# A change to a kernel

A Trainium2 kernel in raw Bass. Each change is traced through the code before it is run; then its result is given, and at the end why.

## The inputs

From the reference program:

~~~python
D_MODEL = 2048
BATCH = 1
SEQ = 256
DEPTH = 1
DEC_BATCH = 8
DEC_SEQ = 4
PAST_LEN = 2048
PAGE_SIZE = 128
SSM_EXPAND = 2
D_INNER = SSM_EXPAND * D_MODEL
HEAD_DIM = 64
SSM_HEADS = D_INNER // HEAD_DIM
N_GROUPS = 8
HEADS_PER_GROUP = SSM_HEADS // N_GROUPS
D_STATE = 128
CONV_WIDTH = 4
CONV_DIM = D_INNER + 2 * N_GROUPS * D_STATE
CHUNK = 128
S5_WIDTH = D_MODEL
S5_GROUP = 16
S5_GROUPS = S5_WIDTH // S5_GROUP
S5_STATE = 64
D_FF = ((8 * D_MODEL // 3 + 255) // 256) * 256
EPS = 1e-6
OFF_XBC = D_INNER
OFF_DT = OFF_XBC + CONV_DIM
OFF_U = OFF_DT + SSM_HEADS
OFF_GA = OFF_U + S5_WIDTH
OFF_GB = OFF_GA + D_MODEL
IN_DIM = OFF_GB + D_MODEL
kernel_name = 'hybrid_ssd_s5_gated_decoder_step'
~~~

The reference program's inputs, by name, type and shape:

~~~text
x_prompt: float32 [1, 256, 2048]
x_sample: float32 [8, 4, 2048]
state_ssm: float32 [1, 8, 64, 64, 128]
state_conv: float32 [1, 8, 3, 6144]
state_s5_re: float32 [1, 8, 128, 64]
state_s5_im: float32 [1, 8, 128, 64]
norm_mix_pre: float32 [1, 2048]
norm_mix_post: float32 [1, 2048]
norm_ffn_pre: float32 [1, 2048]
norm_ffn_post: float32 [1, 2048]
w_in: float32 [1, 2048, 16448]
conv_w: float32 [1, 4, 6144]
conv_b: float32 [1, 6144]
dt_bias: float32 [1, 64]
a_log: float32 [1, 64]
d_ssm: float32 [1, 64]
norm_ssm: float32 [1, 4096]
w_ssm_out: float32 [1, 4096, 2048]
s5_lambda_re: float32 [1, 128, 64]
s5_lambda_im: float32 [1, 128, 64]
s5_log_dt: float32 [1, 128]
s5_b_re: float32 [1, 128, 64, 16]
s5_b_im: float32 [1, 128, 64, 16]
s5_c_re: float32 [1, 128, 16, 64]
s5_c_im: float32 [1, 128, 16, 64]
s5_d: float32 [1, 2048]
w_glu: float32 [1, 2048, 4096]
w_out: float32 [1, 2048, 2048]
w_ffn_up: float32 [1, 2048, 11264]
w_ffn_down: float32 [1, 5632, 2048]
~~~

## The kernel

This version passes the check below. Parts that the changes do not touch are left out, as marked.

~~~python
from contextlib import ExitStack
import numpy as np
import concourse.bass as bass
from concourse import mybir
F32 = mybir.dt.float32
F32R = mybir.dt.float32r
ALU = mybir.AluOpType
ACT = mybir.ActivationFunctionType
ds = bass.ds
P = 128
D_MODEL = 2048
SEQ = 256
DB = 8
DL = 4
# ... lines 15 to 18 left out
HEADS = D_INNER // HD
NG = 8
HG = HEADS // NG
NS = 128
# ... lines 23 to 26 left out
S5C = 16
# ... lines 28 to 30 left out
OFF_B = OFF_XBC + D_INNER
# ... lines 32 to 35 left out
KT = D_MODEL // P
# ... lines 37 to 42 left out
PAIRS = S5G // 2
NK = T // DL
PB = 8
# ... lines 46 to 62 left out
assert C_TAIL == 240 and C_END == 692
U_ORDER = (0, 4, 1, 5, 2, 6, 3, 7)
# ... lines 65 to 71 left out
IN0 = 12
SCAN0 = IN0 + 16
T0 = SCAN0 + 5
OUT0 = SCAN0 + 31
# ... lines 76 to 84 left out
SHARED = {
# ... lines 86 to 109 left out
    'r_product': ('conv_tapped', 144), 'r_copied': ('conv_in_ready', 48), 't_product': ('conv_rows', 48),
# ... lines 111 to 132 left out
def build(nc, a, o):
# ... lines 134 to 140 left out
    acs_dram = nc.dram_tensor("acs_scratch", (HEADS, T), F32, kind="Internal").ap()
    eac_dram = nc.dram_tensor("eac_scratch", (HEADS, T - P), F32, kind="Internal").ap()
    mix_dram = nc.dram_tensor("mix_scratch", (P, 3, KT, T), F32, kind="Internal").ap()
    outer_dram = nc.dram_tensor("outer_scratch", (DB * DL, 4, 512 + NS), F32, kind="Internal").ap()
    u_dram = nc.dram_tensor("u_scratch", (D_MODEL, DL * NK), F32, kind="Internal").ap()
    y5_dram = nc.dram_tensor("y5_scratch", (D_MODEL, DL * NK), F32, kind="Internal").ap()
    base = 16576
    top = nc.sbuf_usable_end
    used = {}
    def sb(name, shape, dt, at):
        n = 4
        for s in shape[1:]:
            n *= s
        end = (at + n + 31) // 32 * 32
        assert end <= top, (name, end, top)
        used[name] = (at, end)
        return nc.alloc_sbuf_tensor_at(name, list(shape), dt, offset=at), end
# ... lines 158 to 166 left out
    cm, at = sb("cm", [P, DB, 32], F32, at)
# ... lines 168 to 176 left out
    sst, at = sb("sst", [P, T], F32, at)
# ... lines 178 to 203 left out
    xws, _ = sb("xws", [64, 512], F32R, used["xw"][0] + 2 * 2048)
    bst, _ = sb("bst", [64, NS], F32R, used["btok"][0] + 2 * 4 * NS)
# ... lines 206 to 212 left out
    bdx, _ = sb("bdx", [32, DB, HEADS], F32, used["yb"][0])
# ... lines 214 to 224 left out
    x_sq, _ = sb("x_sq", [P, D_MODEL], F32, h_at)
# ... lines 226 to 232 left out
    assert at <= used["xc"][0]
    x_at = used["xc"][0]
    u2, _ = sb("u2", [P, PAIRS, NK], F32, x_at)
    bbt, _ = sb("bbt", [P, 3, PAIRS, S5C], F32, x_at)
    uo, _ = sb("uo", [P, 2, T], F32, used["u2"][1] - 2 * T * 4)
    assert used["uo"][0] >= used["zs"][0] and used["uo"][1] <= used["zs"][0] + 4 * T * 4
    tt5, at = sb("tt5", [P, DL, PAIRS, S5C], F32, used["u2"][1])
    gs5 = tt5[:, 0]
    bb5, _ = sb("bb5", [P, 2, PAIRS, S5C], F32, used["xdt"][0])
    assert used["bb5"][0] >= used["tt5"][0] + 4 * PAIRS * S5C and used["bb5"][1] <= used["xws"][0]
    ct5, at = sb("ct5", [P, 2, PAIRS, S5C], F32, at)
    pq5, at = sb("pq5", [P, 2, DL - 1, PAIRS], F32, at)
    gth, _ = sb("gth", [P, 2, T], F32, used["tm5"][1])
    st5, at = sb("st5", [P, 72, 2, PAIRS], F32, top // 128 * 128 - 72 * 2 * PAIRS * 4)
    assert used["st5"][0] >= used["pq5"][1] and used["pq5"][1] >= used["abc"][0]
    assert used["gth"][1] <= used["en5"][0]
    assert used["st5"][0] + 64 * 2 * PAIRS * 4 >= used["h0"][0]
    pr5, at = sb("pr5", [P, 14, PAIRS], F32, used["craw"][0])
    assert at <= used["hist"][0]
    scr5, _ = sb("scr5", [P, 2, 2 * PAIRS], F32, used["cm"][0])
    rt5, _ = sb("rt5", [P, 2, P], F32, used["cm"][0])
    po5, at = sb("po5", [P, 2, DL, PAIRS], F32, used["tokv"][0])
    a4t, at = sb("a4t", [P, 2, 2, PAIRS], F32, at)
    assert at <= used["tokv"][1]
    lam, at = sb("lam", [P, 3, PAIRS], F32, used["po5"][1] + 2 * PAIRS * 4)
    assert at <= used["tokv"][1]
    dd5, _ = sb("dd5", [P, PAIRS, S5C], F32, used["bb5"][0])
    tbd, _ = sb("tbd", [P, 2, PB, 64], F32, used["pw5"][0])
    fin5, at = sb("fin5", [P, 2, 9, PAIRS], F32, used["ct5"][0])
    tmf, at = sb("tmf", [P, 9, PAIRS], F32, at)
    assert at <= used["ct5"][1]
    yt5, _ = sb("yt5", [P, KT, T], F32, used["u2"][0])
    gsq, at = sb("gsq", [P, 2, T], F32, used["tt5"][0])
    gar, at = sb("gar", [P, 2, T], F32, at)
    assert at <= used["tt5"][1]
# ... lines 268 to 276 left out
    assert at <= used["mg_hi"][0]
    x1F, _ = sb("x1F", [P, KT, T], F32, used["v_hi"][0])
# ... lines 279 to 283 left out
    assert at <= free_at
    fsq, at = sb("fsq", [P, 2, T], F32, used["tokv"][0])
    assert at <= used["tokv"][1]
    with ExitStack() as ctx:
# ... lines 288 to 294 left out
        def sem(name):
            name, _ = SHARED.get(name, (name, 0))
            if name not in sems:
                sems[name] = ctx.enter_context(nc.semaphore(name))
            return sems[name]
# ... lines 300 to 306 left out
        def reach(name, v):
            return sem(name), v + SHARED.get(name, (name, 0))[1]
        def wait(eng, name, v):
            if not isinstance(v, int) or v > 0:
                eng.wait_ge(*reach(name, v))
# ... lines 312 to 316 left out
        def front(i):
            return (s2, s3) if i % 2 == 0 else (s0, s1)
        def back(i):
            return front(i + 1)
# ... lines 321 to 332 left out
        def _(sp):
# ... lines 334 to 336 left out
            def load(c, q, slot, src, n=1024, two=False):
                if not isinstance(c, int) or c >= RING:
                    sp.wait_ge(lo_ready, c - (RING - 1))
                dst = raw[:, slot, 0:n]
                if two:
                    dst = dst.rearrange("p (t s n) -> p t s n", t=n // 256, s=2)
                    halves = [(dst[:, :, k, :], src[:, :, k, :]) for k in range(2)]
                else:
                    dst = dst.rearrange("p (t n) -> p t n", n=src.shape[-1])
                    halves = [(dst[:, 0:2], src[:, 0:2]), (dst[:, 2:], src[:, 2:])]
# ... lines 347 to 352 left out
            def conv_history(n):
                wait(sp, "conv_in_ready", n * 6)
# ... lines 355 to 358 left out
            def acs_load(n, k):
                v = abc[:, 2 * k:2 * k + 2, :].rearrange("p h t -> p (h t)")
                src = acs_dram.rearrange("(g h) t -> g (h t)", g=NG)[ds(n, 1), 2 * k * T:(2 * k + 2) * T]
                sp.dma_start(v, src.to_broadcast([P, 2 * T])).then_inc(sem("acs_landed"), 16)
            def decay_load(n):
                src = eac_dram.rearrange("(g i h) t -> h g i t", g=NG, h=2)
                for h in range(2):
                    sp.dma_start(ee[64 * h:64 * h + 64, :, :],
                                 src[h, ds(n, 1), :, :].to_broadcast([64, 4, T - P])).then_inc(sem("decay_landed"), 16)
            def side_dmas(t, g, ssd, conv):
                if ssd and t == 3:
                    conv_store(g)
                if ssd and t == 4:
                    if not (isinstance(g, int) and g == 0):
                        wait(sp, "off2_added", g)
# ... lines 374 to 390 left out
            def group_chunk(t, g):
                j, kc, n = (t - 8) // 4, (t - 8) % 4, g + 1
                c, q = chunk_at(g, t), quarter(g, t)
                if j == 0:
                    src = w_in[kc * 512:(kc + 1) * 512, OFF_B:OFF_B + 2 * NG * NS].rearrange(
                        "(t p) (s n) -> p t s n", p=P, s=2)[:, :, :, ds(n * P, P)]
                    load(c, q, t % 4, src, two=True)
# ... lines 398 to 400 left out
            def g2_chunk(t, c, q, m):
                src = w_ssm_out.rearrange("(g t p) n -> g p t n", t=4, p=P)[m, :, :, t * 256:(t + 1) * 256]
                load(c, q, t % 4, src)
# ... lines 404 to 506 left out
            def opening_load(u):
                sp.wait_ge(lo_ready, C_UP + u - (RING - 1))
                src = w_up[u * P:(u + 1) * P, :].rearrange("p (s n) -> p s n", s=2)[:, :, 0:4 * P]
                for k in range(2):
                    sp.dma_start(raw[:, u % 4, k * 512:(k + 1) * 512], src[:, k, :]).then_inc(landed[u % 4], 16)
# ... lines 512 to 515 left out
            def down(k, i):
                r0, n = (i * 4, 4) if i < 8 else (32 + (i - 8) * 3, 3)
                src = w_down[r0 * P:(r0 + n) * P, :].rearrange("(t p) n -> p t n", p=P)[:, :, ds(k * 256, 256)]
# ... lines 519 to 539 left out
        def _(pool):
# ... lines 541 to 566 left out
            pool.memset(sst[:, :], 0.0).then_inc(made, 1)
            pool.memset(cm[:, :, :], 0.0).then_inc(made, 1)
# ... lines 569 to 581 left out
            def outer_rows(g):
                pool.wait_ge(sem("bst_ready"), g + 1)
                wait(pool, "outer_landed", 16 * g)
# ... lines 585 to 590 left out
                wait(pool, "h0_product", DB * g)
# ... lines 592 to 615 left out
            def u2_load(q):
# ... lines 617 to 619 left out
                wait(pool, "u2_landed", 128 * q)
                for e in range(2):
                    for j in range(4):
                        src = u_dram.rearrange("(x e c) (j k) -> e j c x k", e=2, c=S5C, j=4)[e, j][:, q * 16:(q + 1) * 16]
                        r = e * 64 + j * 16
                        pool.dma_start(u2[r:r + 16, q * 16:(q + 1) * 16, :], src).then_inc(sem("u2_landed"), 16)
# ... lines 626 to 634 left out
            def y_store(q):
                pool.wait_ge(sem("s5_y_copied"), 4 * q + 4)
                wait(pool, "y5_stored", 128 * q)
                for e in range(2):
                    for j in range(4):
                        dst = y5_dram.rearrange("(x e c) (j k) -> e j c x k", e=2, c=S5C, j=4)[e, j][:, q * 16:(q + 1) * 16]
                        r = e * 64 + j * 16
                        pool.dma_start(dst, u2[r:r + 16, q * 16:(q + 1) * 16, :]).then_inc(sem("y5_stored"), 16)
            def y_load(q):
                pool.wait_ge(sem("y5_stored"), 128 * (q + 1))
                wait(pool, "yt_landed", 64 * q)
                for h in range(2):
                    for i in range(2):
                        p0 = 4 * (2 * q + i)
                        src = y5_dram.rearrange("(p g x) t -> g p x t", g=2, x=2 * S5C)[h, p0:p0 + 4]
                        pool.dma_start(yt5[:, 4 * q + 2 * h + i, :], src).then_inc(sem("yt_landed"), 16)
# ... lines 651 to 662 left out
        def _(act):
            copy = lambda out, in_, **k: nc.scalar.activation(out, in_, ACT.Copy, **k)
            act.dma_start(vraw[0:16, 2, :], a['norm_mix_pre'][0].rearrange("(i p) -> i p", p=P)).then_inc(sem("pre_landed"), 16)
            def split(c, q, slot, n=1024):
# ... lines 667 to 669 left out
                copy(w_hi[:, slot, 0:n], raw[:, slot, 0:n]).then_inc(hi_ready, 1)
# ... lines 671 to 681 left out
            for i in range(KT):
                act.wait_ge(sem("x_turned"), i + 1)
                copy(h_hi[:, i, :], x_bank[i % 6][:, 0:T], scale=vec[:, N_PRE + i:N_PRE + i + 1]).then_inc(sem("h_rounded"), 1)
# ... lines 685 to 688 left out
            def conv_in(k, n, c_last, par):
                act.wait_ge(multiplied, c_last + 1)
                wait(act, "conv_tapped", n * 18 + 3 * (k - 1))
                wait(act, "conv_out", n * 6 + (k - 1))
                b = k % 2
                src = acc_of(par, 8 + k // 2)[k % 2]
                copy(craw[:, b, 3:3 + SEQ], src[:, 0:SEQ])
                row = craw[:, b, SEQ + 3:XR].rearrange("p (b t) -> p b t", t=7)
                copy(row[:, :, 3:7], src[:, SEQ:T].rearrange("p (b t) -> p b t", t=DL))
                act.wait_ge(sem("history_landed"), n * 16 + 16)
                copy(row[:, :, 0:3], hist[:, k, :].rearrange("p (b t) -> p b t", t=3)).then_inc(sem("conv_in_ready"), 1)
# ... lines 700 to 704 left out
                act.wait_ge(sem("conv_tapped"), n * 18 + 3 * (k + 1))
                nc.scalar.activation(cth[:, k % 2, :], cacc[:, k % 2, :], ACT.Tanh).then_inc(sem("conv_tanh"), 1)
            def z_tanh(k, n, c_last, par):
                act.wait_ge(multiplied, c_last + 1)
                wait(act, "y2_ready", n)
# ... lines 710 to 715 left out
            def side_work(t, g, par, ssd, conv, part="both"):
                n = g + 1
                c0 = chunk_at(g, 0)
                if ssd and part != "conv":
                    for k in (2, 3) if t == 0 else ():
                        z_tanh(k, g, c0 - 1 if not (isinstance(g, int) and g == 0) else C_IT0 - 1, 1 - par)
                    if t == 1:
                        act.wait_ge(sem("b_turned"), g + 1)
                        wait(act, "prompt_state_stored", g * 16)
                        copy(btok[:, 0:2, :], s0[:, 0:256].rearrange("p (c n) -> p c n", c=2))
                        copy(ht[0:32, 0:NS], s0[0:32, 256:384])
                        if g > 0:
                            act.wait_ge(sem("outer_stored"), 16 + 64 * g)
                        copy(bst[0:32, :], s0[0:32, 256:384]).then_inc(sem("btok_ready"), 1)
                    if t == 8:
                        act.wait_ge(sem("xw_ready"), g * 3 + 3)
                        copy(xws[0:32, :], offe[0:32, :]).then_inc(sem("xws_rounded"), 1)
                    if t == 7:
                        act.wait_ge(sem("ht_ready"), g + 1)
                        act.wait_ge(sem("bst_ready"), g + 1)
                        copy(ht[:, :], s1[:, :]).then_inc(sem("ht_copied"), 1)
                    if t == 13:
                        act.wait_ge(sem("h0_read"), g + 1)
                        act.wait_ge(sem("off1_added"), g + 1)
                        copy(offe[:, :], s3[:, :]).then_inc(sem("read_copied"), 1)
                    if t == 24:
# ... lines 742 to 744 left out
                        for i in range(4):
                            copy(y_hi[:, i, :], yb[:, i, :], scale=gnv[:, 0, i:i + 1]).then_inc(sem("y_rounded"), 1)
# ... lines 747 to 762 left out
            copy(dtT[:, :], acc[0][0:HEADS, 0:T]).then_inc(sem("dt_copied"), 1)
            for t in range(8, 28):
# ... lines 765 to 773 left out
                if t == 12:
                    act.wait_ge(sem("acs_turned"), 1)
                    copy(acsT[:, :], s1[0:HEADS, 0:T]).then_inc(sem("acs_copied"), 1)
# ... lines 777 to 799 left out
            def u_copy(k, m):
# ... lines 801 to 803 left out
                copy(uo[:, m, :].rearrange("p (j k) -> p j k", j=DL),
                     acc[2 * ((15 + k) % 2) + m][:, 0:T].rearrange("p (k j) -> p j k", j=DL)).then_inc(sem("u_ready"), 1)
                if m == 1:
                    act.wait_ge(sem("u_ready"), 2 * k + 2)
                    g2, p0 = U_ORDER[k] // 4, U_ORDER[k] % 4 * 8
                    for h in range(2):
                        dst = u_dram.rearrange("(p g x) t -> g p x t", g=2, x=2 * S5C)[g2, p0 + 4 * h:p0 + 4 * h + 4]
                        act.dma_start(dst, uo[:, h, :]).then_inc(sem("u_stored"), 16)
# ... lines 812 to 820 left out
            def s5_parameters(t):
# ... lines 822 to 833 left out
                if t == 35:
                    act.wait_ge(*reach("c_landed", 32))
                    copy(ct5[:, 1], ct5[:, 1], scale=-1.0).then_inc(sem("c_ready"), 1)
# ... lines 837 to 842 left out
            def gate(k):
                wait(act, "gate_stored", 16 * k)
# ... lines 845 to 847 left out
                act.wait_ge(*reach("gate_tanh", 2 * k + 2))
                act.dma_start(mix_dram[:, 1 + k // 8, 2 * (k % 8):2 * (k % 8) + 2, :], gth[:, :, :]).then_inc(sem("gate_stored"), 16)
            def p_copy(i, k):
                if i == 0:
                    act.wait_ge(*reach("ya_stored", 16 * 4))
                act.wait_ge(sem("q_turned"), i * 2 + (k + 1))
                wait(act, "p_product", i * 2)
                copy(pw5[:, k, :, :], front(i)[k][:, :].rearrange("p (r m) -> p r m", m=P)).then_inc(sem("p_ready"), 1)
            def inputs_copy(i, part):
                act.wait_ge(sem("p_product"), i * 2 + (part + 1))
# ... lines 858 to 869 stand in the diff
                if i == 0:
                    act.wait_ge(sem("responses_shifted"), 96)
                    act.wait_ge(sem("p_product"), 16)
                wait(act, "t_product", i * 2 - 2)
                for j in range(DL):
                    last = copy(tbd[:, i % 2, :, 16 * j:16 * j + 16], tt5[:, DL - 1 - j, i * PB:i * PB + PB, :])
                last.then_inc(sem("tbd_ready"), 1)
            def t_copy(i, g2):
                act.wait_ge(*reach("t_product", i * 2 + 2))
                v = u2[:, i * PB:i * PB + PB, :].rearrange("p (r g) k -> p g r k", g=2)[:, g2]
                copy(v, ((s0, s1), (s2, s3))[i % 2][g2][:, 0:4 * NK].rearrange("p (g k) -> p g k", k=NK)).then_inc(sem("t_copied"), 1)
            def states_lay(i, k0=0):
                if i == 0:
                    act.wait_ge(sem("scan_stepped"), 2 * 63 + 1)
                wait(act, "y5_product", i * 2 - 2)
                copy(so5[:, i % 2, :, :, k0:NK],
                     st5[:, k0:NK, :, i * PB:i * PB + PB].rearrange("p k c g -> p c g k")).then_inc(sem("states_laid"), 1)
            def states_lay_first():
                act.wait_ge(sem("scan_stepped"), 2 * 55 + 1)
                copy(so5[:, 0, :, :, 0:56], st5[:, 0:56, :, 0:PB].rearrange("p k c g -> p c g k")).then_inc(sem("first_laid"), 1)
            def gelu_square(j):
                for i in (2 * j, 2 * j + 1):
                    act.wait_ge(sem("yt_landed"), 64 * (i // 4 + 1))
                    wait(act, "gelu_arg", i - 1)
# ... lines 894 to 898 left out
            def v_round(j):
                act.wait_ge(sem("y5_product"), 16)
                act.wait_ge(*reach("s5_scanned", 1))
                for i in (2 * j, 2 * j + 1):
                    act.wait_ge(*reach("gelu_out", i + 1))
                    copy(v_hi[:, i, :], yt5[:, i, :]).then_inc(sem("v_rounded"), 1)
# ... lines 905 to 907 left out
            for z in range(SLOTS):
# ... lines 909 to 911 left out
                    ya_store(z - 2)
                if z == 7:
                    norm(1, 1.0 / D_INNER, 1)
                if z == 0:
                    u_copy(4, 0)
# ... lines 917 to 924 stand in the diff
                        p_copy(i, 0)
# ... lines 926 to 933 stand in the diff
                    states_lay(0, 56)
                if 0 <= out_block(z) < 7:
                    states_lay(out_block(z) + 1)
                if z > GATE0 and z % 4 == 0:
                    gate((z - GATE0) // 4 - 1)
# ... lines 939 to 953 left out
            def glu(k, b):
# ... lines 955 to 957 left out
                wait(act, "merged", k - 1)
                nc.scalar.activation(gl[:, b, 0, :], acc[2 * ((129 + b) % 2) + 1][:, 0:T], ACT.Tanh, scale=0.25).then_inc(sem("glu_tanh"), 1)
                act.wait_ge(*reach("glu_summed", k + 1))
                copy(mg_hi[:, ds(k, 1), :].rearrange("p o t -> p (o t)"), gl[:, b, 1, :]).then_inc(sem("glu_rounded"), 1)
# ... lines 962 to 967 left out
            def squared(k, b, c_last, s_sq, s_sum, sq, base_og):
                for m in range(2):
# ... lines 970 to 973 left out
                    wait(act, s_sum, k * 2 + (m - 1))
# ... lines 975 to 979 left out
            def rstd_copy(n):
                act.wait_ge(*reach("rstd_spread", n))
                act.wait_ge(*reach("x1_scaled", 1))
                copy(rstd[:, :], s0[:, 0:T]).then_inc(sem("rstd_copied"), 1)
# ... lines 984 to 1000 left out
            def h2_round(i):
                act.wait_ge(*reach("x1_ready", i + 1))
                copy(h_hi[:, i, :], x1F[:, i, :], scale=vec[:, N_FPRE + i:N_FPRE + i + 1]).then_inc(sem("h2_rounded"), 1)
            def x1_square(i):
                wait(act, "x1_summed", i - 1)
# ... lines 1006 to 1008 left out
            def opening_copy(b):
# ... lines 1010 to 1013 left out
                copy(fo[:, b, 1, :], opening_bank[b][0][:, 0:T])
                copy(fo[:, b, 2, :], opening_bank[b][1][:, 0:T]).then_inc(sem("opening_copied"), 1)
# ... lines 1016 to 1018 left out
            def f_round(k, v):
                act.wait_ge(*reach("f_out", k + 1))
                copy(f_hi[:, ds(k, 1), :].rearrange("p o t -> p (o t)"), v[:, 2, :]).then_inc(sem("f_rounded"), 1)
# ... lines 1022 to 1046 left out
            def up(k, b, ahead=0):
                for t in range(ahead, 4):
                    splits(k, C_UP, t)
                wait(act, "f_split", k - 1)
# ... lines 1051 to 1070 left out
            for i in range(PE_TILES):
                act.wait_ge(sem("y_product"), i + 1)
                copy(fW[:, i, :], sum_bank[i][:, 0:T]).then_inc(sem("y_copied"), 1)
# ... lines 1074 to 1078 left out
        def _(dve):
# ... lines 1080 to 1111 left out
            def conv_taps(k, n):
                b = k % 2
                dve.wait_ge(sem("conv_in_ready"), n * 6 + (k + 1))
                wait(dve, "conv_stored", n * 16)
# ... lines 1116 to 1121 left out
                        ALU.mult, ALU.add).then_inc(sem("conv_tapped"), 1)
                    dve.wait_ge(sem("conv_tapped"), n * 18 + (3 * k + j))
            def conv_silu(k, n, parn):
                b = k % 2
                dve.wait_ge(sem("conv_tanh"), n * 6 + (k + 1))
                dst = xc[:, parn, k, :]
                stt(dst[:, 0:SEQ], cth[:, b, 0:SEQ], 1.0, cacc[:, b, 0:SEQ], ALU.add, ALU.mult)
                smp = lambda v: v[:, SEQ + 3:XR].rearrange("p (b t) -> p b t", t=7)[:, :, 0:DL]
                th7 = cth[:, b, SEQ + 3:XO]
                stt(dst[:, SEQ:T - DL].rearrange("p (b t) -> p b t", t=DL),
# ... lines 1132 to 1164 left out
            def squares_added(g):
# ... lines 1166 to 1170 left out
                tt(sst[:, :], sst[:, :], yb[:, 0, :], ALU.add).then_inc(sem("y_summed"), 1)
            def side_work(t, g, par, ssd, conv, part="both"):
                n = g + 1
                if ssd and part != "conv":
                    if t == 8 and not (isinstance(g, int) and g == 0):
                        squares_added(g - 1)
                    if t == 0:
                        for k in (2, 3):
                            z_silu(k, g, par, 1 - par)
                        wait(dve, "y_split", g * 4)
# ... lines 1181 to 1216 left out
                    if t == 9:
                        dve.wait_ge(sem("y0_ready"), g + 1)
                        wait(dve, "y_summed", g * 3)
# ... lines 1220 to 1228 left out
                    if t == 10:
                        wait(dve, "h0_read", g)
# ... lines 1231 to 1384 left out
            def s5_parameters(t):
# ... lines 1386 to 1432 left out
                qr, qi = bc(pr(12), S5C, 2), bc(pr(13), S5C, 2)
# ... lines 1434 to 1460 left out
            def matrices(i, part, bd, src, pows, re_sub, im_rev, s, n=DL):
                block = slice(i * PB, i * PB + PB)
                xr, xi = [bc(src[:, k, block, :], n, 2) for k in range(2)]
                qr, qi = [bc(pows[:, k, 0:n, block].rearrange("x j p -> x p j"), S5C, 3) for k in range(2)]
                v = [tm5[:, k, 0:PB * n * S5C].rearrange("x (p j c) -> x p j c", p=PB, j=n) for k in range(2)]
                x0, q0, x1, q1, op = ((xr, qr, xi, qi, re_sub), (xi, qr, xr, qi, im_rev))[part]
                tt(v[0], x0, q0, ALU.mult).then_inc(sem(s + "_products"), 1)
                tt(v[1], x1, q1, ALU.mult).then_inc(sem(s + "_products"), 1)
                dve.wait_ge(*reach(s + "_products", i * 4 + (2 * part + 2)))
                dst = bd[:, part, :, :].rearrange("x p (j c) -> x p j c", j=DL)
                if n < DL:
                    dve.tensor_copy(dst[:, :, n, :], src[:, part, block, :])
                tt(dst[:, :, 0:n, :], v[0], v[1], op).then_inc(sem(s + "_matrices"), 1)
                dve.wait_ge(*reach(s + "_matrices", i * 2 + (part + 1)))
            def responses_copy(i):
                dve.wait_ge(*reach("r_product", i + 1))
                wait(dve, "g_product", i)
                dve.tensor_copy(rt5[:, 0, :], front(i)[0][:, 0:P])
                dve.tensor_copy(rt5[:, 1, :], front(i)[1][:, 0:P]).then_inc(sem("r_copied"), 1)
# ... lines 1480 to 1489 stand in the diff
                    dve.wait_ge(multiplied, C_TAIL + 8)
                if i < 2 and part == 0:
                    dve.wait_ge(*reach(("ya_front", "ya_stored")[i], 16 * 4))
                wait(dve, "r_product", i - 1)
                matrices(i, part, (qc, qc2)[i % 2], bb5, pq5, ALU.subtract, ALU.add, "q", n=DL - 1)
            def o_matrices(i, part):
                if i < 2:
                    dve.wait_ge(*reach("r_product", 7 + i))
                    dve.wait_ge(sem("c_ready"), 1)
                wait(dve, "y5_product", i * 2 - 2)
                matrices(i, part, (qc, qc2)[i % 2], ct5, po5, ALU.add, ALU.subtract, "o")
            def y_add(i):
                dve.wait_ge(*reach("t_copied", i * 2 + 2))
                for g2 in range(2):
                    dve.wait_ge(sem("y5_product"), i * 2 + (g2 + 1))
                    bank = ((s0, s1), (s2, s3))[i % 2][g2]
                    v = u2[:, i * PB:i * PB + PB, :].rearrange("p (r g) k -> p g r k", g=2)[:, g2]
                    tt(v, v, bank[:, 0:4 * NK].rearrange("p (g k) -> p g k", k=NK), ALU.add).then_inc(sem("s5_y_copied"), 1)
            col = lambda n: st5[:, n, :, :]
            scr = scr5[:, :, :].rearrange("p k (c g) -> p k c g", c=2)
            halves = [slice(0, PAIRS // 2), slice(PAIRS // 2, PAIRS)]
# ... lines 1511 to 1521 left out
            def skip_added():
                dve.wait_ge(*reach("skip_landed", 16))
                dve.wait_ge(sem("gs_ready"), 8)
# ... lines 1525 to 1534 left out
            def gelu_arg(j):
                for i in (2 * j, 2 * j + 1):
                    dve.wait_ge(*reach("gelu_squared", i + 1))
                    wait(dve, "gelu_out", i - 1)
# ... lines 1539 to 1547 left out
            for z in range(SLOTS):
# ... lines 1549 to 1551 left out
                first = 2 * (z - SCAN0) + 1
                scan = SCAN0 <= z < OUT0
                if z == SCAN0:
                    dve.wait_ge(sem("p_copied"), 32)
# ... lines 1556 to 1562 left out
                    scan_products(first + 1)
                    scan_sums(first + 1)
                s5_parameters(28 + z)
                if z == 1:
                    squares_added(NG - 1)
# ... lines 1568 to 1576 stand in the diff
                if 1 <= i + 1 < 8:
                    q_matrices(i + 1, part)
                if i == 7:
                    o_matrices(0, part)
                if z == SCAN0 + 1:
                    skip_added()
# ... lines 1583 to 1622 left out
            dve.memset(sst[:, :], 0.0).then_inc(sem("sst_zero"), 1)
            def summed(k, b, s_sq, s_sum, sq, dst, s_dst, w, base_og):
                last = isinstance(k, int) and k == 7
                for m in range(2):
                    dve.wait_ge(*reach(s_sq, k * 2 + (m + 1)))
                    ts(tile(dst, k * 2 + m), acc[2 * ((base_og + b) % 2) + m][:, 0:T], vec[:, ds(k * 2 + (w + m), 1)], None,
                       ALU.mult).then_inc(sem(s_dst), 1)
                    if not last:
                        wait(dve, s_sum, k * 2 + m)
                        tt(sst[:, :], sst[:, :], sq[:, m, :], ALU.add).then_inc(sem(s_sum), 1)
# ... lines 1633 to 1652 left out
            dve.memset(sst[:, :], 0.0).then_inc(sem("sst_zero"), 1)
# ... lines 1654 to 1666 left out
            def square_add(i):
                dve.wait_ge(*reach("x1_squares", i + 1))
                tt(sst[:, :], sst[:, :], msq[:, i % 2, :], ALU.add).then_inc(sem("x1_summed"), 1)
# ... lines 1670 to 1719 left out
            def up(k, b, ahead=0):
# ... lines 1721 to 1724 left out
                wait(dve, "f_split", k - 1)
# ... lines 1726 to 1744 left out
            dve.memset(sst[:, :], 0.0).then_inc(sem("sst_zero"), 1)
# ... lines 1746 to 1776 left out
        def _(pe):
            mm = pe.matmul
            one = dict(start=True, stop=True)
            def turn(out, in_):
                k = in_.shape[0]
                return pe.transpose(out, in_, ident[0:k, 0:k])
            def chunk(c, slot, pair, xh, xl, tiles, first, last, width=2 * P, split=None, between=None):
                pe.wait_ge(lo_ready, c + 1)
                n = len(tiles)
                for i, kt in enumerate(tiles):
                    if split is not None:
                        pe.wait_ge(sem("y_split"), split + i)
                    for m in range(width // P):
                        o_ = acc[2 * pair + m][:, 0:T]
                        at_ = i * width + m * P
                        wh, wl = w_hi[:, slot, at_:at_ + P], w_lo[:, slot, at_:at_ + P]
                        mm(o_, wh, xh[:, kt, :], start=first and i == 0, stop=False)
                        mm(o_, wh, xl[:, kt, :], start=False, stop=False)
                        done = mm(o_, wl, xh[:, kt, :], start=False, stop=last and i == n - 1)
# ... lines 1796 to 1799 left out
            for r in range(WARM):
                mm(s2[:, 0:P], ones[:, :], ident[:, :], **one)
                if r == WARM - 10:
                    pe.wait_ge(sem("pre_landed"), 16)
                    turn(s0[:, 0:16], vraw[0:16, 2, :]).then_inc(sem("vec_turned"), 1)
            def x_turns(j):
                pe.wait_ge(sem("x_scales"), 3 + j)
                tiles = range(4 * j, 4 * j + 4)
                for tile_set in [(i,) for i in tiles] if j == 0 else (tiles,):
                    for i in tile_set:
                        if i >= 6:
                            pe.wait_ge(sem("h_ready"), i - 5)
                        for c, (t0, n) in enumerate(TOK[:2]):
                            turn(x_bank[i % 6][:, t0:t0 + n], xnat[0:n, c, i * P:(i + 1) * P])
                    for i in tile_set:
                        turn(x_bank[i % 6][:, SEQ:T], xnat[0:T - SEQ, 2, i * P:(i + 1) * P]).then_inc(sem("x_turned"), 1)
            x_turns(0)
            for c in range(4):
                if c < 3:
                    x_turns(c + 1)
                if c == 2:
                    pe.wait_ge(sem("params_landed"), 16 * 11)
                    for src, n, col in ((2, 112, 0), (0, 96, 112), (1, 96, 208), (3, 48, 304)):
                        last = turn(s0[:, col:col + n], vraw[0:n, src, :])
# ... lines 1824 to 1826 left out
            def dt_turns():
                pe.wait_ge(sem("dt_copied"), 1)
                for c, (t0, n) in enumerate(TOK):
                    last = turn(s1[0:n, c * HEADS:(c + 1) * HEADS], dtT[:, t0:t0 + n])
# ... lines 1831 to 1862 left out
            def within(bank, c, g):
                t0, n = TOK[c]
                pe.wait_ge(sem("m_ready"), g * 3 + (c + 1))
                for j in range(HG):
                    r = 64 * (j % 2)
                    last = mm(bank[r:r + 64, (j // 2) * n:(j // 2 + 1) * n], xdt[0:n, c, j * HD:(j + 1) * HD],
                              abc[0:n, j, t0:t0 + n], **one)
                return last
            def side_work(t, g, par, ssd, conv, part="both"):
                n = g + 1
                bT, cT = xc[:, par, 0, :], xc[:, par, 1, :]
                if ssd and part != "conv":
                    if t == 0:
                        wait(pe, "off2_scaled", g)
                        wait(pe, "h0_updated", g * 8)
# ... lines 1878 to 1880 left out
                        for c, (t0, m) in enumerate(TOK):
                            last = turn(s0[0:m, c * P:(c + 1) * P], bT[:, t0:t0 + m])
# ... lines 1883 to 1886 left out
                        for c in range(2):
                            for i in range(4):
                                last = turn((s2, s3)[c][:, i * P:(i + 1) * P], xc[:, par, 2 + i, c * P:(c + 1) * P])
                        last.then_inc(sem("x01_turned"), 1)
                    if t == 6:
                        pe.wait_ge(sem("btok_ready"), g + 1)
                        pe.wait_ge(sem("xdt_ready"), g * 3 + 2)
                        for i in range(4):
                            last = turn(s3[0:32, i * P:(i + 1) * P], xc[:, par, 2 + i, SEQ:T])
# ... lines 1896 to 1908 left out
                    if t == 12:
# ... lines 1910 to 1914 left out
                        for b in range(DB):
# ... lines 1916 to 1918 left out
                            last = mm(s3[32 * r:32 * r + 32, :], cm[:, b, :], h0[:, b, :], start=b < 4, stop=b >= 4)
                        last.then_inc(sem("h0_read"), 1)
                    if t == 14:
                        pe.wait_ge(sem("read_copied"), g + 1)
                        for i in range(4):
                            last = turn(s3[:, i * P:(i + 1) * P], offe[:, i * P:(i + 1) * P])
                        last.then_inc(sem("off2_ready"), 1)
                    if t in H0_PRODUCTS:
# ... lines 1927 to 1934 left out
                        for r in range(4):
                            rows = slice(32 * r, 32 * r + 32)
# ... lines 1937 to 1971 left out
            def sum_squares():
                mm(s0[:, 0:T], ones[:, :], sst[:, :], **one).then_inc(sem("squares_summed"), 1)
# ... lines 1974 to 1987 left out
                    if ready:
                        pe.wait_ge(*reach(ready, 4 * kc + 4))
                    chunk(k * 4 + (c0 + kc), kc, pair, xh, xl, range(4 * kc, 4 * kc + 4), kc == 0, kc == 3)
            def q_turn(i):
                pe.wait_ge(sem("q_matrices"), i * 2 + 2)
# ... lines 1993 to 1999 stand in the diff
                    last.then_inc(sem("q_turned"), 1)
            def responses(i):
                q = (qc, qc2)[i % 2]
                pe.wait_ge(sem("p_ready"), i * 2 + 2)
                for k in range(2):
                    for r in range(4):
                        for g2 in range(2):
                            rows = slice(64 * g2, 64 * g2 + 64)
                            pair = i * PB + 2 * r
                            last = mm(front(i)[g2][32 * r:32 * r + 32, 0:P],
                                      ct5[rows, k, pair:pair + 2, :].rearrange("p g c -> p (g c)"),
                                      q[rows, k, 2 * r:2 * r + 2, :].rearrange("p e m -> p (e m)"),
                                      start=k == 0, stop=k == 1)
# ... lines 2013 to 2039 stand in the diff
                pe.wait_ge(sem("tbd_ready"), i + 1)
                wait(pe, "t_copied", i * 2 - 2)
                banks = ((s0, s1), (s2, s3))[i % 2]
                for r in range(4):
                    for e in range(2):
                        for g2 in range(2):
                            rows, half, p = slice(64 * e, 64 * e + 64), 64 * (e ^ g2), 2 * r + g2
                            last = mm(banks[g2][half:half + 64, r * NK:(r + 1) * NK], tbd[rows, i % 2, p, :], u2[rows, i * PB + p, :], **one)
                            if r == 3 and e == 1:
                                last.then_inc(sem("t_product"), 1)
            def s5_out(i):
# ... lines 2051 to 2057 left out
                wait(pe, "s5_y_copied", i * 2 - 2)
                for r in range(4):
                    for k in range(2):
                        for e in range(2):
                            for g2 in range(2):
                                rows, half = slice(64 * g2, 64 * g2 + 64), 64 * (e ^ g2)
                                last = mm(banks[g2][half:half + 64, r * NK:(r + 1) * NK], q[rows, k, 2 * r + e, :],
                                          so5[rows, i % 2, k, 2 * r + e, :], start=k == 0, stop=k == 1)
                                if r == 3 and k == 1 and e == 1:
                                    last.then_inc(sem("y5_product"), 1)
# ... lines 2068 to 2084 stand in the diff
                        t_products(i - 1)
                        t_products(i)
                if out_block(z) >= 0 and kt == 2:
                    s5_out(out_block(z))
            pe.wait_ge(sem("y_split"), 32)
            for z in range(SLOTS):
                c, kc = C_TAIL + z, z % 4
                between = lambda kt: s5_piece(z, kt)
# ... lines 2093 to 2115 left out
            def glu(k, b, ready=None):
                if isinstance(k, int) and k < 2:
                    pe.wait_ge(*reach("gate_tanh", 30 + 2 * k))
                wait(pe, "acc_freed", k - 1)
# ... lines 2120 to 2131 left out
            def closing(pair, slot, xh, xl, tiles, sq, s_sq, s_sum, meanwhile):
                for m in range(2):
                    o_ = acc[2 * pair + m][:, 0:T]
                    for i, kt in enumerate(tiles):
                        at_ = i * 2 * P + m * P
                        wh, wl = w_hi[:, slot, at_:at_ + P], w_lo[:, slot, at_:at_ + P]
                        mm(o_, wh, xh[:, kt, :], start=False, stop=False)
                        mm(o_, wh, xl[:, kt, :], start=False, stop=False)
                        done = mm(o_, wl, xh[:, kt, :], start=False, stop=i == len(tiles) - 1)
                        if m == 1 and i == 0:
                            pe.wait_ge(*reach(s_sum, 14))
                            token_sums(sst, start=True, stop=False)
# ... lines 2144 to 2155 left out
            def hold(n, bank):
                pe.wait_ge(freed, 23)
                for _ in range(n):
                    mm(bank[:, 0:P], ones[:, :], ident[:, :], **one)
# ... lines 2160 to 2190 left out
            def opening_first():
                pe.wait_ge(lo_ready, C_UP + 1)
                pe.wait_ge(*reach("h2_rounded", 1))
                for part in range(2):
                    if part == 1:
                        pe.wait_ge(*reach("h2_ready", 1))
                    for b in range(4):
# ... lines 2198 to 2202 left out
                        for m in range(2):
                            o_ = opening_bank[b][m][:, 0:T]
                            at_ = m * 4 * P + b * P
                            wh, wl = w_hi[:, 0, at_:at_ + P], w_lo[:, 0, at_:at_ + P]
# ... lines 2207 to 2212 left out
            def opening_chunk(u):
                pe.wait_ge(lo_ready, C_UP + u + 1)
                pe.wait_ge(*reach("h2_ready", u + 1))
                for b in range(4):
                    for m in range(2):
                        o_ = opening_bank[b][m][:, 0:T]
                        at_ = m * 4 * P + b * P
                        wh, wl = w_hi[:, u % 4, at_:at_ + P], w_lo[:, u % 4, at_:at_ + P]
# ... lines 2221 to 2226 left out
            def x1_sums():
                pe.wait_ge(*reach("x1_summed", KT))
                pe.wait_ge(*reach("opening_copied", 4))
                token_sums(sst, start=True, stop=True).then_inc(sem("sums_ready"), 1)
# ... lines 2231 to 2281 left out
def kernel(**inputs):
# ... lines 2283 to 2332 left out
~~~

## The check

Each version is built for the chip and then run in the instruction-level simulator with its race detector on. The run must end, and the outputs must be finite and agree with the reference within bounds. A version can fail by a data race, a semaphore race, a deadlock, NaN or inf, wrong values, a read of memory that it has not written, or a refusal by the build. The simulator fills memory that was never written with NaN and refuses most reads of bytes that still belong to an earlier tile.

## Change 1, to the kernel above

~~~diff
--- before.py
+++ after.py
@@ -858,12 +858,12 @@
                 if i == 0 and part == 0:
                     act.wait_ge(sem("y_summed"), 3 * NG)
                     groups_stored(act)
-                r0, n = (0, 3) if part == 0 else (3, 1)
+                r0, n, at_ = (0, 3, 0) if part == 0 else (3, 1, P)
                 block = slice(i * PB, i * PB + PB)
                 states = st5[:, 1:64, :, block].rearrange("p k c (r e) -> p e c r k", e=2)
                 ends = en5[:, :, :, block].rearrange("p k c (r e) -> p e c r k", e=2)
                 for e in range(2):
-                    src = (back(i)[e] if part == 0 else front(i)[1 - e])[:, 0:2 * n * NK].rearrange("p (r c k) -> p c r k", c=2, k=NK)
+                    src = (back(i)[e] if part == 0 else front(i)[e])[:, at_:at_ + 2 * n * NK].rearrange("p (r c k) -> p c r k", c=2, k=NK)
                     copy(states[:, e, :, r0:r0 + n, :], src[:, :, :, 0:63])
                     copy(ends[:, e, :, r0:r0 + n, :], src[:, :, :, 63:72]).then_inc(sem("p_copied"), 1)
             def t_block(i):
@@ -917,8 +917,6 @@
                     u_copy(4, 1)
                 if z in (12, 13, 16, 17, 20, 21):
                     u_copy(5 + (z - 12) // 4, z % 4)
-                if IN0 < z < SCAN0 and z % 2 == 0:
-                    inputs_copy((z - IN0) // 2 - 1, 1)
                 if IN0 <= z < SCAN0:
                     i = (z - IN0) // 2
                     if z % 2 == 0:
@@ -926,8 +924,7 @@
                         p_copy(i, 1)
                     else:
                         inputs_copy(i, 0)
-                        if i == 7:
-                            inputs_copy(i, 1)
+                        inputs_copy(i, 1)
                 if z == OUT0 - 1:
                     states_lay_first()
                 if z == OUT0:
@@ -1480,10 +1477,11 @@
             def gs_copy(i):
                 dve.wait_ge(sem("g_product"), i + 1)
                 dst = gs5[:, i * PB:i * PB + PB, :].rearrange("p (r g) c -> p g r c", g=2)
-                src = front(i)[0][:, 2 * P:4 * P].rearrange("p (g r x) -> p g r x", g=2, r=4)
                 for e in range(2):
-                    r = slice(64 * e, 64 * e + 64)
-                    last = dve.tensor_copy(dst[r], src[r, :, :, e * S5C:(e + 1) * S5C])
+                    for g2 in range(2):
+                        r = slice(64 * e, 64 * e + 64)
+                        src = front(i)[g2][:, 3 * P:4 * P].rearrange("p (r x) -> p r x", r=4)
+                        last = dve.tensor_copy(dst[r, g2], src[r, :, e * S5C:(e + 1) * S5C])
                 last.then_inc(sem("gs_ready"), 1)
             def q_matrices(i, part):
                 if i == 0 and part == 0:
@@ -1568,9 +1566,9 @@
                 if z == 8:
                     norm(1)
                 i, part = (z - IN0) // 2, z % 2
+                if 1 <= i <= 8 and part == 0:
+                    gs_copy(i - 1)
                 if 0 <= i < 8 and part == 1:
-                    gs_copy(i)
-                if 0 <= i < 8 and part == 0:
                     responses_copy(i)
                 if z in (IN0 - 3, IN0 - 2):
                     q_matrices(0, z - IN0 + 3)
@@ -1993,7 +1991,7 @@
                 if i == 0:
                     pe.wait_ge(sem("rms_ready"), 1)
                     pe.wait_ge(sem("c_ready"), 1)
-                wait(pe, "p_copied", i * 4 - 2)
+                wait(pe, "p_copied", i * 4)
                 for k in range(2):
                     for r in range(4):
                         last = turn(front(i)[k][:, r * P:(r + 1) * P], (qc, qc2)[i % 2][:, k, 2 * r:2 * r + 2, :].rearrange("p e m -> p (e m)"))
@@ -2013,27 +2011,24 @@
                 last.then_inc(sem("r_product"), 1)
             def responses_turn(i):
                 pe.wait_ge(*reach("r_copied", i + 1))
+                pe.wait_ge(sem("p_copied"), i * 4 + 4)
                 for g2 in range(2):
-                    last = turn(front(i)[0][:, (2 + g2) * P:(3 + g2) * P], rt5[:, g2, :])
+                    last = turn(front(i)[g2][:, 3 * P:4 * P], rt5[:, g2, :])
                 last.then_inc(sem("g_product"), 1)
-            def inputs(i, part):
-                if part == 0:
-                    pe.wait_ge(*reach("u2_landed", 128 * (i // 2 + 1)))
-                    pe.wait_ge(sem("p_ready"), i * 2 + 2)
-                    wait(pe, "gs_ready", i)
-                    wait(pe, "p_copied", i * 4)
-                else:
-                    pe.wait_ge(sem("gs_ready"), i + 1)
-                for r in range(3) if part == 0 else (3,):
+            def inputs(i):
+                pe.wait_ge(*reach("u2_landed", 128 * (i // 2 + 1)))
+                wait(pe, "gs_ready", i)
+                for r in range(4):
                     for k in range(2):
-                        at_ = (2 * (r % 3) + k) * NK
+                        at_ = (2 * r + k) * NK if r < 3 else P + k * NK
                         for e in range(2):
                             rows = slice(64 * e, 64 * e + 64)
-                            bank = back(i)[e] if part == 0 else front(i)[1 - e]
+                            bank = back(i)[e] if r < 3 else front(i)[e]
                             for g2 in range(2):
                                 cols = slice(64 * g2, 64 * g2 + 64)
                                 last = mm(bank[cols, at_:at_ + NK], pw5[rows, k, r, cols], u2[rows, i * PB + 2 * r + g2, :], **one)
-                last.then_inc(sem("p_product"), 1)
+                    if r >= 2:
+                        last.then_inc(sem("p_product"), 1)
             def t_products(i):
                 if i == 0:
                     pe.wait_ge(sem("p_copied"), 32)
@@ -2068,17 +2063,15 @@
             def s5_piece(z, kt):
                 if IN0 <= z < SCAN0:
                     i = (z - IN0) // 2
-                    if z % 2 == 0 and kt == 0:
+                    if z % 2 == 0 and kt == 1:
+                        q_turn(i)
                         if i > 0:
-                            inputs(i - 1, 1)
-                        q_turn(i)
-                    if z % 2 == 0 and kt == 2:
+                            responses_turn(i - 1)
+                    if z % 2 == 1 and kt == 0:
                         responses(i)
-                    if z % 2 == 1 and kt == 1:
-                        responses_turn(i)
-                        inputs(i, 0)
-                    if z == SCAN0 - 1 and kt == 3:
-                        inputs(7, 1)
+                        inputs(i)
+                if z == SCAN0 and kt == 0:
+                    responses_turn(7)
                 if T0 <= z < T0 + 24:
                     i = (z - T0) // 3
                     if (z - T0) % 6 == 5 and kt == 0:
~~~

### Trace

1. Hunks in order.
- ACT `inputs_copy`: part 1 reads `front(i)[e]` from column 128 instead of `front(i)[1 - e]` from column 0.
- ACT slots: both parts now run at odd z.
- DVE `gs_copy`: reads `front(i)[g2][:, 384:512]`, with four copies instead of two.
- DVE slots: `gs_copy(i - 1)` at even z (14 to 28); `responses_copy(i)` at odd z.
- PE `q_turn`: waits `p_copied` at i*4 instead of i*4 - 2.
- PE `responses_turn`: gains `p_copied` i*4 + 4 and writes columns 384:512 of both front banks.
- PE `inputs`: one call, with r = 3 in `front(i)[e]` at columns 128 to 271; `p_product` is raised after r = 2 and r = 3.
- PE slots: `q_turn(i)` and `responses_turn(i-1)` at even z, kt 1; `responses(i)` and `inputs(i)` at odd z, kt 0; `responses_turn(7)` at z = 28.

2. Sizes. T = 288 and NK = 72. For r < 3, `at_` runs 0, 72, ..., 360, ending at 432. For r = 3, it is 128 and 200, ending at 272. All stay below 512 fp32, one bank. ACT views 0:432 and 128:272 as (r c k), matching 2r + k. The r = 3 block is disjoint in bytes from the responses at 0:128 and the turns at 384:512.

3. Are the `gs_copy` values the same? A turned response has 32-column groups r, each holding e halves of 16. The new source is `"p (r x) -> p r x", r=4`, with x = 32, sliced at e*16. The destination `dst[r, g2]` is [64, 4, 16], as is the source. The values agree.

4. Semaphore counts. Each block gives `p_product` 2 and `p_copied` 2 parts times 2 e = 4. Part 0 waits 2i + 1, raised by the last r = 2 matmul; part 1 waits 2i + 2. Matmuls complete in program order per the Trainium skill's TensorE page, so one increment covers the earlier ones. The last values are 16 and 32, as `t_block` and `t_products` expect.

5. Can the slots deadlock? For i = 0, z = 12: `q_turn(0)` uses q matrices made at z = 9 and 10, and ACT makes `p_ready` 2. At z = 13 PE passes `responses(0)` and `inputs(0)`; DVE answers with `r_copied`, ACT with `p_copied` 4. At z = 14, `q_turn(1)` needs q matrices from DVE z = 12 and 13, and `p_copied` 4; both exist. `responses_turn(0)` then needs `r_copied` 1 and `p_copied` 4. DVE at z = 14 runs `gs_copy(0)` first, on `g_product` 1. At z = 15, `inputs(1)` needs `gs_ready` 1. Nothing points forward. The middle block i = 4 repeats this with `p_copied` 16 and `gs_ready` 4.

6. Last trip. DVE at z = 28 waits `p_copied` 32, supplied by ACT at z = 27 from `inputs(7)`. PE at z = 28 needs `r_copied` 8, issued by DVE at z = 27. `gs_copy(7)` then waits `g_product` 8, and `skip_added` at z = 29 waits `gs_ready` 8. No printed wait closes a cycle.

7. Bank reuse between blocks. `q_turn(i)` overwrites `front(i)`, which is `back(i-1)`, read by ACT part 0 of i - 1: closed by `wait(pe, "p_copied", i * 4)`. The older `gs_copy(i-2)` read is closed by `inputs(i-1)` waiting `gs_ready` i - 1 on the same engine. `inputs(i)` at r = 2 covers columns 288:432 of `back(i)`, where block i - 1's turned responses occupy 384:512; `wait(pe, "gs_ready", i)` protects them. `pw5` is protected by `wait(act, "p_product", i * 2)`, and `rt5` by `wait(dve, "g_product", i)`.

8. The removed `p_ready` wait of `inputs`: `responses(i)` directly before it on PE waits `p_ready` 2i + 2, so `pw5` and the front banks are released by ACT. `responses_turn(i)` waits for `p_copied` 4i + 4, hence writes no bank ACT is still reading.

9. Accumulation. `responses(i)` finishes its k = 1 matmuls before `inputs(i)` starts its `**one` matmuls. A start clears bits across the bank and quadrants, but no group is open there. Row tile 64*g2 goes to bank g2 in `responses`, and row tile 64*e to bank e in `inputs`, so each bank sees one row tile between them.

10. What orders the r = 3 matmuls against DVE's read of the same front banks? `responses(i)` raises `r_product`; DVE waits `reach("r_product", i + 1)` and reads `front(i)[0][:, 0:P]`, then `front(i)[1][:, 0:P]`. PE meanwhile continues into `inputs(i)`, whose only waits are `u2_landed` and `gs_ready` i. That `gs_ready` value comes from `gs_copy(i-1)` at the preceding even slot, before DVE issues `responses_copy(i)`. It therefore does not prove `r_copied` i + 1.

11. With i = 0: DVE reads s2 and s3 at 0:128 after `r_product` 1. PE runs 24 matmuls into s0 and s1, then eight into s2 and s3 at 128:272. `wait(pe, "gs_ready", 0)` is no wait. With i = 4 the pair is again s2/s3; with i = 7 it is s0/s1. The bytes are disjoint, but all four quadrants of the same bank are involved. The PSUM page says a TensorE write and a VectorE read in one bank and quadrant collide even on disjoint columns. Formerly `inputs(i, 0)` followed `responses_turn(i)`, whose `r_copied` wait ordered the copies, and part 1 also waited `gs_ready` i + 1. The new order drops that protection.

12. Could the 24 preceding matmuls close it? They give only elapsed time, while DVE may still be finishing `q_matrices(i+1, 0)` before its two copies. No semaphore joins them. ACT part 1 also reads `front(i)[e]` after `p_product` 2i + 2 with no `r_copied` wait, so ACT and DVE reads can meet in one bank; that page includes read against read.

13. After the scan begins, `t_products(0)` overwrites s0/s1 at z = 33. `tbd_ready` requires `responses_shifted` 96. The producer's wait on `gs_ready` is left out; no fault is asserted there.

14. Values, counts and slot order hold. The unordered pair is PE's r = 3 write against DVE's `responses_copy` in the same PSUM bank, repeated in all eight blocks. The doubt is whether the detector judges this by order or only by actual overlap in time. The forecast is a PSUM bank conflict.

Verdict before the run: it fails with a data race (chance of passing: 36 in 100).

### Result

The version failed with a data race.

~~~text
PsumBankConflict: PSUM bank conflict (core 0): PE WRITE(side2) and the earlier DVE READ(side2) both use PSUM bank 6, partitions 0-31, and nothing orders them: the earlier instruction is DVE instruction #1624 and engine PE is only synchronized with DVE instructions through #1616.
Prior Instruction I-8830 : DVE TensorCopy wait:S[conv_tapped]>=145 out=[dt.float32@rt5_123_set:[[256, 128], [1, 128]]] in=[dt.float32@side2_set:[[512, 128], [1, 128]]] 
Current Instruction I-18701 :  PE Matmult out=[dt.float32@side2_set+128:[[512, 64], [1, 72]]] in=[dt.float32@u2_112_set+432:[[4608, 64], [1, 72]], dt.float32@pw5_109_set+384:[[1024, 64], [1, 64]]] start_tensor_calc=True stop_tensor_calc=True tile_size=(64, 64) tile_position=(0, 0) 
~~~

## Trying a fix

Steps 10 and 11 found it: bank 6 is s2, the DVE TensorCopy with `conv_tapped` >= 145 is `responses_copy(0)`, and the PE write at `side2_set+128` from `u2` offset 432 is `inputs(0)` at r = 3. PE must wait for `r_copied` i + 1 there.

~~~diff
--- before.py
+++ after.py
@@ -2020,4 +2020,6 @@
                 wait(pe, "gs_ready", i)
                 for r in range(4):
+                    if r == 3:
+                        pe.wait_ge(*reach("r_copied", i + 1))
                     for k in range(2):
                         at_ = (2 * r + k) * NK if r < 3 else P + k * NK
~~~

The wait puts both DVE copies before the r = 3 writes, and ACT's part 1 read follows through `p_product` 2i + 2. No count changes. `responses_copy(i)` needs only `r_product` i + 1 and `g_product` i, both raised earlier on PE. The new risk is a left-out DVE wait in the same odd slot that needs PE past this point, or a later fault near `t_products(0)`; both look unlikely. Chance of passing: 86 in 100.

The patched version failed with a data race.

~~~text
RaceCondition: Single-core race (core 0)
WRITE(scr5_122) without proper synchronization with prior op READ(rt5_123) which is PE instruction #7500, but this WRITE is only synchronized with PE instructions through #7475.
Prior Instruction I-19553 :  PE Matmult wait:S[p_copied]>=32 out=[dt.float32@side0_set+384:[[512, 128], [1, 128]]] in=[dt.float32@ident_49_set:[[128, 128], [1, 128]], dt.float32@rt5_123_set:[[256, 128], [1, 128]]] start_tensor_calc=True stop_tensor_calc=True is_transpose=True tile_size=(128, 128) tile_position=(0, 0) 
Current Instruction I-9031 : DVE TensorTensor wait:S[scan_stepped]>=2 out=[dt.float32@scr5_122_set:[[256, 128], [64, 4], [1, 32]]] in=[dt.float32@st5_120_set+128:[[9216, 128], [0, 2], [64, 2], [1, 32]], dt.float32@a4t_125_set:[[256, 128], [64, 4], [1, 32]]] op=AluOpType.mult  update:S[scan_products]++1
~~~

### A second try, on top of the first

The PSUM conflict is gone; a fault it hid now shows. `rt5` and `scr5` both start at `cm`. PE instruction #7500, waiting `p_copied` 32, is a transpose in `responses_turn(7)` that reads `rt5`. The DVE multiply, waiting `scan_stepped` 2, is likely `scan_products(1)` at z = 28; it overwrites `scr5`, ordered with PE only through #7475. Change 1 put this turn at z = 28 and `gs_copy(7)`, with its `g_product` 8 wait, after the scan's start; formerly both came at z = 27. DVE needs `g_product` 8 beside its `p_copied` 32 wait. With the turn left at z = 28, that wait could block a left-out weight split which PE needs, so the turn goes to z = 27, kt 3, where `inputs(7, 1)` stood.

~~~diff
--- before.py
+++ after.py
@@ -1552,4 +1552,5 @@
                 if z == SCAN0:
                     dve.wait_ge(sem("p_copied"), 32)
+                    dve.wait_ge(sem("g_product"), 8)
                     dve.wait_ge(sem("s5_states_landed"), 16)
                     dve.drain().then_inc(sem("scan_stepped"), 3)
@@ -2073,5 +2074,5 @@
                         responses(i)
                         inputs(i)
-                if z == SCAN0 and kt == 0:
+                if z == SCAN0 - 1 and kt == 3:
                     responses_turn(7)
                 if T0 <= z < T0 + 24:
~~~

`g_product` 8 follows both transposes, so every scan write comes after the last read of `rt5`. PE at z = 27 needs `r_copied` 8, already waited for at r = 3, and `p_copied` 32, which ACT gives at z = 27 after `inputs(7)` at kt 0. DVE at z = 28 then looks back only. Counts stay the same. The remaining risk is a further fault in left-out scan or shift lines. Chance of passing: 86 in 100.

The patched version passed the check.

The run confirms that the two edits with the r = 3 wait satisfy the check; nothing was run on a chip. Both orders are missing ones, so the patch cures the faults. It gives up the overlap of the r = 3 matmuls with DVE's copies, and the change's z = 28 slot for `responses_turn(7)`. That move rests on a guess at left-out weight splits; no run tried the `g_product` wait with the turn left at z = 28, so the need for the move is unproven. The name `scan_products(1)` is inferred as well, since its body is left out; the message itself gives the write to `scr5`.

## Why change 1 failed

The first rule is from the PSUM page: two engines in one bank and quadrant must be ordered, even at disjoint columns. Before the change, the `r_copied` wait of `responses_turn(i)` came ahead of both parts of `inputs(i)` on PE, and part 1 also waited `gs_ready` i + 1. By that page a real overlap on the chip raises `PSUM_COLLISION` and gives the reader mostly wrong data. Not run there.

The second rule is that, for their order, two tensors on the same bytes count as one tensor to every reader and writer. A wait before each rewrite of `rt5` does not cover a write through `scr5`. Before the change, `gs_copy(7)` made DVE wait for the last transposes in the slot before the scan. In the changed version the `p_copied` wait at `SCAN0` does not replace it, because `responses_turn(7)` itself waits for `p_copied` 32, so its reads of `rt5` come after everything that wait counts.

The trace in hindsight. Steps 10 and 11 decided the first fault, with the right pair and block 0. Step 14's doubt is settled: the detector reports that nothing orders the pair. Its "slot order hold" is false, as the second run showed. Step 6 followed DVE and PE through z = 28 without the scan's writes, and step 7's "`rt5` by `wait(dve, "g_product", i)`" covers only `responses_copy`, not writes through `scr5`.

Step 13 is also false: "`t_products(0)` overwrites s0/s1 at z = 33". The guard `(z - T0) % 6 == 5` with T0 = 33 first holds at z = 38, where `t_products(0)` and `t_products(1)` both run. Its open question about the producer's `gs_ready` wait rests on left-out lines.

Step 12's meeting of DVE and ACT reads in one bank was not reported. In the patched version it is ordered: PE waits for `r_copied` i + 1 before the matmuls that raise `p_product` 2i + 2, for which ACT part 1 waits.

To carry over. When matmuls are moved into free columns of a PSUM bank, or ahead of a step that waited for another engine's copy, check that a semaphore orders them against each other engine's access to that bank and quadrant, even where the columns are disjoint. When a step moves to a later slot, check also which tensors share the bytes it reads or writes, and that it is still ordered against the accesses to those bytes that it now meets.
